# Latent attention layer and gated linear recurrent layer, both with memory attention

A Trainium2 kernel in Tile, and a series of changes to it. Each change is traced through the code, then its result is given.

The kernel keeps fp32 accuracy by splitting each operand into a high and a low F32R part and summing three TensorE products per term. The first layer runs twelve causal heads and four memory heads: `max_pass` and `mem_max` find each query's maximum, `neg_max_row` stores its negative as an extra contraction row, and `attn_unit` forms scores in PSUM banks 0 to 2, takes their Exp into SBUF and sums values in banks 3 and 4. `run_units` issues the score part of a unit ahead of the value part of older units, and generators such as `qk_proj` fill the gaps. The second layer walks `ORD` over six channel blocks of projection, convolution and scan, then multiplies each block by its Silu gate and projects the result. `load_w` streams weights through a small ring of tiles, and waits derived from the recorded tile accesses order the engines.

## The inputs

The reference program's inputs, by name, type and shape:

~~~text
x: float32 [1, 1024, 1024]
mem: float32 [1, 256, 1024]
positions: int32 [1, 1024]
mla_w_in: float32 [1, 1024, 1952]
mla_q_norm: float32 [1, 384]
mla_w_uq: float32 [1, 384, 1152]
mla_kv_norm: float32 [1, 256]
mla_w_ukv: float32 [1, 256, 1536]
lru_w_in: float32 [1, 1024, 2048]
lru_conv_w: float32 [1, 4, 768]
lru_conv_b: float32 [1, 768]
lru_w_rgate: float32 [1, 12, 64, 64]
lru_b_rgate: float32 [1, 768]
lru_w_igate: float32 [1, 12, 64, 64]
lru_b_igate: float32 [1, 768]
lru_lambda: float32 [1, 768]
w_mem_kv: float32 [2, 1024, 512]
w_out: float32 [2, 1024, 1024]
ln_g: float32 [2, 1024]
ln_b: float32 [2, 1024]
~~~

## The kernel

This version passes the check below. Parts that the changes do not touch are left out, as marked.

~~~python
import math
from contextlib import ExitStack
import numpy as np
import concourse.bass as bass
import concourse.tile as tile
from concourse import mybir
from concourse._compat import with_exitstack
F32 = mybir.dt.float32
F32R = mybir.dt.float32r
I32 = mybir.dt.int32
BF16 = mybir.dt.bfloat16
AF = mybir.ActivationFunctionType
ALU = mybir.AluOpType
AX = mybir.AxisListType
PSUM = bass.MemoryType.PSUM
DRAM = bass.MemoryType.DRAM
S = 1024
ALPHA = (2.0 * 2) ** 0.25
EPS = 1e-6
MAGIC = 12582912.0
INV_FREQ = [
    '0x1.0000000000000p+0', '0x1.1feb340000000p-1', '0x1.43d1360000000p-2', '0x1.6c310e0000000p-3',
# ... lines 23 to 26 left out
def _twopi_parts():
    rest, parts = 2.0 * math.pi, []
    for _ in range(4):
        e = math.floor(math.log2(rest))
        q = 2.0 ** (e - 11)
        p = math.floor(rest / q) * q
        parts.append(p)
        rest -= p
    return parts
@with_exitstack
def hybrid_kernel(ctx: ExitStack, tc: tile.TileContext, io):
    nc = tc.nc
    PE, ACT, DVE, POOL, SP = nc.tensor, nc.scalar, nc.vector, nc.gpsimd, nc.sync
    main = ctx.enter_context(tc.tile_pool(name="main", bufs=1))
    small = ctx.enter_context(tc.tile_pool(name="small", bufs=2))
    psum = ctx.enter_context(tc.tile_pool(name="psum", bufs=1, space=PSUM))
    dram = ctx.enter_context(tc.tile_pool(name="dram", bufs=1, space=DRAM))
    def open_pool(name, side="left"):
        p = tc.tile_pool(name=name, bufs=1, reuse_waits="tile", side=side)
        return p, p.__enter__()
    def close_pool(h):
        h[0].__exit__(None, None, None)
    ident = main.tile([128, 128], F32, name="ident")
    cmask = main.tile([128, 512], BF16, name="cmask")
    cmaskT = main.tile([128, 128], BF16, name="cmaskT")
    vecs = main.tile([128, 53], F32, name="vecs")
    R16 = main.tile([128, S], F32R, name="R16")
    R17 = main.tile([128, S], F32R, name="R17")
    GA = [main.tile([128, S], F32, name=f"GA{i}") for i in range(4)]
    Pf = [main.tile([128, 512], F32, name=f"Pf{i}") for i in range(4)]
    Of = [main.tile([128, S], F32, name=f"Of{i}") for i in range(2)]
    wf = [main.tile([128, S], F32, name=f"wf{i}") for i in range(2)]
    bank = [psum.tile([128, 512], F32, name=f"bank{i}") for i in range(8)]
    pr = open_pool("pr", "right")
    R = [pr[1].tile([128, S], F32R, name=f"R{i}") for i in range(12)]
    ph = [pr[1].tile([128, 512], F32R, name=f"ph{i}") for i in range(4)]
    pl = [pr[1].tile([128, 512], F32R, name=f"pl{i}") for i in range(4)]
    def f32(ap):
        return ap.bitcast(F32)
    def hi_copy(eng, out, in_):
        if eng is POOL:
            POOL.tensor_scalar(out=out, in0=in_, scalar1=1.0, scalar2=0.0, op0=ALU.mult, op1=ALU.add)
        elif eng is ACT:
            ACT.copy(out, in_)
        else:
            DVE.tensor_copy(out, in_)
    def split(src, hi, lo, eng):
        hi_copy(eng, hi, src)
        DVE.tensor_tensor(out=lo, in0=src, in1=f32(hi), op=ALU.subtract)
# ... lines 76 to 78 left out
    def wsplit(src, hi, lo):
        split(src, hi, lo, weng[0])
    def load_w(ap, n):
        j = wjob[0]
        wjob[0] += 1
        st = wf[j % 2][:, :n]
        SP.dma_start(st, ap)
        nb = len(ring["hi"])
        hi, lo = ring["hi"][j % nb], ring["lo"][j % nb]
        wsplit(st, hi[:, :n], lo[:, :n])
        return hi, lo
    def mm3(out, parts):
        n = len(parts)
        for i, (lh, ll, rh, rl) in enumerate(parts):
            PE.matmul(out, lh, rh, start=(i == 0), stop=False)
            PE.matmul(out, lh, rl, start=False, stop=False)
            PE.matmul(out, ll, rh, start=False, stop=(i == n - 1))
    def rsqrt(v, n, small, eng=None):
        i1 = small.tile([128, n], I32, tag=f"rq_i{n}", name="rq_i")
        y = small.tile([128, n], I32, tag=f"rq_y{n}", name="rq_y")
        t = small.tile([128, n], F32, tag=f"rq_t{n}", name="rq_t")
# ... lines 100 to 114 left out
    sm_h = tc.tile_pool(name="sma", bufs=3)
    sma = sm_h.__enter__()
    xh = [pa[1].tile([128, S], F32R, name=f"xh{k}") for k in range(8)]
    xl = [pa[1].tile([128, S], F32R, name=f"xl{k}") for k in range(8)]
    G = GA + [p0[1].tile([128, S], F32, tag=f"g{j}", name=f"GP{j}") for j in range(4)]
# ... lines 120 to 123 left out
    wstage = wf + Of + [pa[1].tile([128, 672], F32, name=f"ws{i}") for i in range(2)]
    def c_mm(s, k, ps):
        sl = slice(s * 128, (s + 1) * 128)
        for j, w in enumerate((384, 288)):
            out = ps[j][:, :w]
            PE.matmul(out, xh[k][:, sl], wch[k][j], start=(k == 0), stop=False)
            PE.matmul(out, xh[k][:, sl], wcl[k][j], start=False, stop=False)
            PE.matmul(out, xl[k][:, sl], wch[k][j], start=False, stop=(k == 7))
    def pair(i):
        return bank[2 * (i % 4)], bank[2 * (i % 4) + 1]
    krn = pa[1].tile([128, 8, 32], F32, name="krn")
    posi = pa[1].tile([128, 8], I32, name="posi")
    invf = pa[1].tile([128, 16], F32, name="invf")
    def x_load(k, a, b):
        SP.dma_start(G[k][:, a:b], io["xT"][k * 128:(k + 1) * 128, a:b])
    def x_split(k, a, b):
        split(G[k][:, a:b], xh[k][:, a:b], xl[k][:, a:b], ACT)
# ... lines 141 to 171 left out
    def c_finish(s, ps):
# ... lines 173 to 176 left out
        sq = sma.tile([128, 2], F32, tag="sq", name="sq")
        for j, (a, b) in enumerate(((0, 384), (384, 640))):
            ACT.activation(g[:, 640:640 + b - a], g[:, a:b], AF.Square, accum_out=sq[:, j:j + 1])
        v = sma.tile([128, 2], F32, tag="rms_v", name="rms_v")
# ... lines 181 to 192 left out
    def proj_T(ps, hi, lo, mh, ml, nk):
        for n in range(2):
            mm3(ps[n], [(hi[:, k * 128:(k + 1) * 128], lo[:, k * 128:(k + 1) * 128], mh(n)[k], ml(n)[k])
                        for k in range(nk)])
    qmem_d = [dram.tile([2, 2, 128, S], F32, name=f"qmem_d{i}") for i in range(2)]
    gate_d = dram.tile([4, 128, S], F32, name="gate_d")
    y_d = dram.tile([8, 128, S], F32, name="y_d")
    kr_d = dram.tile([2, 32, S], F32, name="kr_d")
    qr_d = dram.tile([3, 2, 128, S], F32, name="qr_d")
    psi = [3]
    def next_ps():
        psi[0] += 1
        return pair(psi[0])
    HALF = [slice(0, 512), slice(512, 1024)]
    def qmem_proj(layer, m, ap, mh, ml, thi, tlo, ps):
        hi, lo = load_w(ap, S)
        proj_T(ps, hi, lo, mh, ml, 8)
        for n, cs in enumerate(HALF):
            ACT.copy(thi[n], ps[n])
            DVE.tensor_tensor(out=tlo[n], in0=ps[n], in1=f32(thi[n]), op=ALU.subtract)
            SP.dma_start(qmem_d[layer][m, 0][:, cs], f32(thi[n]))
            SP.dma_start(qmem_d[layer][m, 1][:, cs], f32(tlo[n]))
# ... lines 215 to 217 left out
    ang = pa[1].tile([128, 8, 16], F32, name="ang")
    kk = pa[1].tile([128, 8, 16], F32, name="kk")
    kh = pa[1].tile([128, 8, 16], F32, name="kh")
    sn = pa[1].tile([128, 8, 16], F32, name="sn")
    cs_ = pa[1].tile([128, 8, 16], F32, name="cs")
    posf = pa[1].tile([128, 8], F32, name="posf")
# ... lines 224 to 238 left out
    kro = pa[1].tile([128, 8, 32], F32, name="kro")
    krt = pa[1].tile([128, 8, 16], F32, name="krt")
# ... lines 241 to 267 left out
    CT, ST = Of
# ... lines 269 to 281 left out
    SHUF = [(i + 16) % 32 for i in range(32)]
    def c_T(t, idx):
        return [x[idx] for x in t]
# ... lines 285 to 300 left out
    def gate0(m, hi, lo, ps):
        for n, cs in enumerate(HALF):
# ... lines 303 to 310 left out
            else:
                t = Pf[2 * (m % 2) + n]
                ACT.activation(t, ps[n], AF.Silu)
                SP.dma_start(gate_d[m - 4][:, cs], t)
    def run_all(g):
        for _ in g:
            pass
    for m in range(6):
        hi, lo = load_w(io["w0"][m], S)
        run_all(gate0(m, hi, lo, next_ps()))
        if 1 <= m <= 3:
            rope_proj(m - 1)
    def kr_rows(st):
        SP.dma_start(f32(st[0])[64:96, :], kr_d[0])
        SP.dma_start(f32(st[1])[64:96, :], kr_d[1])
        POOL.memset(f32(st[0])[96:97, :], 1.0)
    def rope_rows(h):
        r0 = (h % 4) * 32
        SP.dma_start(f32(sets[h % 4][2])[64:96, :], qr_d[h // 4, 0, r0:r0 + 32, :])
        SP.dma_start(f32(sets[h % 4][3])[64:96, :], qr_d[h // 4, 1, r0:r0 + 32, :])
    def evac_head(ps, h, which, cs):
        hi, lo = sets[h % 4][which:which + 2]
        src = ps[(h % 2) * 64:(h % 2 + 1) * 64, :]
        ACT.copy(hi[0:64, cs], src)
        DVE.tensor_tensor(out=lo[0:64, cs], in0=src, in1=f32(hi)[0:64, cs], op=ALU.subtract)
    def qk_mm(ps, hi, lo, which, cs):
        o, mh, ml, nk = (384, ckh, ckl, 2) if which == 0 else (0, cqh, cql, 3)
        mm3(ps, [(hi[:, o + k * 128:o + (k + 1) * 128], lo[:, o + k * 128:o + (k + 1) * 128],
                  mh[k][:, cs], ml[k][:, cs]) for k in range(nk)])
    mbank = [bank[5], bank[6], bank[7]]
    mi = [0]
    def next_m():
        mi[0] += 1
        return mbank[mi[0] % len(mbank)]
    rows = []
    DELAY = 3
    def flush_rows(force=False):
        for r in list(rows):
            r[0] -= 1
            if force or r[0] < 0:
                rows.remove(r)
                r[1]()
    def neg_max_row(mx, dst_row):
        nm = small.tile([128, 8], F32, tag="nm", name="nm")
        DVE.tensor_reduce(out=nm, in_=mx, axis=AX.X, op=ALU.max, negate=True)
        def row():
            ps = next_m()
            PE.transpose(ps[0:8, 0:128], nm, ident)
            nmt = small.tile([8, 128], F32R, tag="nmt", name="nmt", bufs=1)
            DVE.tensor_copy(nmt, ps[0:8, 0:128])
            SP.dma_start(f32(dst_row()).rearrange("o (a b) -> o a b", a=8), f32(nmt))
        rows.append([DELAY, row])
    def max_pass(h, halves=None):
        kh_, kl_, qh_, ql_ = sets[h % 4] if not halves else [None] * 4
        mx = small.tile([128, 8, 2], F32, tag="mx", name="mx")
        POOL.memset(mx, -3.0e38)
        for i in range(8):
            for a in range(0, (i + 1) * 128, 512):
                w = min(512, (i + 1) * 128 - a)
                out = next_m()[:, 0:w]
                if halves:
                    q, k = halves[2 + i // 4][0:96, i % 4 * 128:(i % 4 + 1) * 128], halves[a // 512][0:96, 0:w]
                else:
                    q, k = qh_[0:96, i * 128:(i + 1) * 128], kh_[0:96, a:a + w]
                PE.matmul(out, q, k, start=True, stop=True)
                if a + w == (i + 1) * 128:
                    DVE.tensor_tensor_reduce(out=out, in0=out, in1=cmask[:, 512 - w:512], scale=1.0, scalar=-3.0e38,
                                             op0=ALU.add, op1=ALU.max, accum_out=mx[:, i, a // 512:a // 512 + 1])
                else:
                    DVE.tensor_reduce(out=mx[:, i, a // 512:a // 512 + 1], in_=out, axis=AX.X, op=ALU.max)
                yield
        neg_max_row(mx, lambda: sets[h % 4][2][96:97, :])
        yield
    sets = [[p0[1].tile([128, S], F32R, tag=f"g{j}", name=f"st0_{j}") for j in range(4)]]
    kr_rows(sets[0])
    rope_rows(0)
    whi, wlo = load_w(io["wqk"][0], 640)
    gws = [load_w(io["w0"][6], S)]
    r1 = slice(32, 64)
    for n, cs in enumerate(HALF):
        SP.dma_start(f32(ph[n])[64:96, :], kr_d[0][:, cs])
        SP.dma_start(f32(ph[2 + n])[64:96, :], qr_d[0, 0, r1, cs])
    held = []
    for i, (which, n) in enumerate(((0, 0), (0, 1), (2, 0), (2, 1))):
        qk_mm(bank[i], whi, wlo, which, HALF[n])
        evac_head(bank[i], 0, which, HALF[n])
        ACT.copy(ph[i][0:64, :], bank[i][64:128, :])
        held.append((bank[i], 1, which, HALF[n]))
    gws.append(load_w(io["w0"][7], S))
    mbank[:] = [bank[6], bank[7]]
    for i in range(2):
        g = gate0(6 + i, *gws[i], (bank[4], bank[5]))
        for _ in range(0):
            next(g, None)
        flush_rows(True)
        for _ in max_pass(i, ph if i else None):
            for _ in range(3):
                next(g, None)
        run_all(g)
    mbank[:] = [bank[5], bank[6], bank[7]]
    sm_h.__exit__(None, None, None)
    close_pool(pa)
    pb = open_pool("pb")
    sets += [[pb[1].tile([128, S], F32R, name=f"st{i}_{j}") for j in range(4)] for i in range(1, 4)]
    VH = [pb[1].tile([128, 1040], F32R, name=f"VH{i}") for i in range(3)]
    VL = [pb[1].tile([128, 1040], F32R, name=f"VL{i}") for i in range(3)]
    den = pb[1].tile([128, S], F32, name="den")
    den_d = dram.tile([16, 2, S], F32, name="den_d")
    for st in sets[1:]:
        kr_rows(st)
    def vview(t):
        return t.rearrange("p (s e d) -> p s e d", s=8, e=2)
    for i in range(3):
        POOL.memset(f32(vview(VH[i]))[:, :, :, 64:65], 1.0)
        POOL.memset(f32(vview(VL[i]))[:, :, :, 64:65], 0.0)
    def qk_proj(p):
        hi, lo = load_w(io["wqk"][p], 640)
        for which in (0, 2):
            for cs in HALF:
                ps = next_m()
                qk_mm(ps, hi, lo, which, cs)
                for e in range(2):
                    evac_head(ps, 2 * p + e, which, cs)
                yield
    def v_proj(g):
        hi, lo = load_w(io["wuv"][g], 512)
        for s2 in range(4):
            ps = next_m()
            for s1 in range(2):
                s = s2 * 2 + s1
                sl = slice(s * 128, (s + 1) * 128)
                mm3(ps[:, s1 * 256:(s1 + 1) * 256],
                    [(ckh[k][:, sl], ckl[k][:, sl], hi[:, k * 256:(k + 1) * 256], lo[:, k * 256:(k + 1) * 256])
                     for k in range(2)])
            mv = ps.rearrange("p (s e d) -> p s e d", s=2, e=4)
            for pp in range(2):
                b = (2 * g + pp) % 3
                oh = vview(VH[b])[:, s2 * 2:s2 * 2 + 2, :, 0:64]
                ol = vview(VL[b])[:, s2 * 2:s2 * 2 + 2, :, 0:64]
                src = mv[:, :, 2 * pp:2 * pp + 2, :]
                ACT.copy(oh, src)
                DVE.tensor_tensor(out=ol, in0=src, in1=f32(oh), op=ALU.subtract)
            yield
    unit = [0]
    def attn_unit(scores, n, scale, blocks, pv, first, last, ops, post=None):
        u = unit[0]
        unit[0] += 1
        ps = bank[u % 3]
        pf, hi, lo = Pf[u % 4], ph[u % 4], pl[u % 4]
        def front():
            scores(ps)
            if len(blocks) == 2:
                z = ps[:, 0:512].rearrange("p (a b) -> p a b", b=128)[:, 0:4:3, :]
                DVE.tensor_tensor(out=z, in0=z, in1=cmaskT.unsqueeze(1).broadcast_to([128, 2, 128]), op=ALU.add)
            elif blocks:
                DVE.tensor_tensor(out=ps[:, 0:128], in0=ps[:, 0:128], in1=cmaskT, op=ALU.add)
            ACT.activation(pf[:, :n], ps[:, :n], AF.Exp, scale=scale)
            ACT.activation(hi[:, :n], ps[:, :n], AF.Exp, scale=scale)
            lo_eng = DVE if u % 4 == 0 else POOL
            lo_eng.tensor_tensor(out=lo[:, :n], in0=pf[:, :n], in1=f32(hi)[:, :n], op=ALU.subtract)
        def back():
            np_ = len(pv)
            for i, (vh, vl, c0, w, q0) in enumerate(pv):
                out = ops[0:65, q0:q0 + w]
                PE.matmul(out, vh, hi[:, c0:c0 + w], start=(first and i == 0), stop=False)
                PE.matmul(out, vl, hi[:, c0:c0 + w], start=False, stop=False)
            for i, (vh, vl, c0, w, q0) in enumerate(pv):
                out = ops[0:65, q0:q0 + w]
                PE.matmul(out, vh, lo[:, c0:c0 + w], start=False, stop=(last and i == np_ - 1))
            if post:
                post()
        return front, back
    def chain(*gens):
        for g in gens:
            yield from g
    pend = []
    def run_units(units, fills, ahead=3):
        done = [0] * len(fills)
        for i, (front, back) in enumerate(units):
            front()
            pend.append(back)
            for j, (gen, n, u0, u1) in enumerate(fills):
                target = n if i + 1 >= u1 else -(-n * (i + 1 - u0) // (u1 - u0))
                while done[j] < target:
                    done[j] += 1
                    next(gen, None)
                if i + 1 >= u1:
                    run_all(gen)
            flush_rows()
            if len(pend) > ahead:
                pend.pop(0)()
    def flush_units():
        while pend:
            pend.pop(0)()
    def finish_chunk(gt, e, c, ops):
        cs = slice(c * 512, (c + 1) * 512)
        y = gt[e * 64:(e + 1) * 64, cs]
        DVE.tensor_tensor(out=y, in0=ops[0:64, :], in1=y, op=ALU.mult)
        ACT.copy(den[32 * e:32 * e + 1, cs], ops[64:65, :])
    def finish_pair(gt, slot):
        rn = small.tile([128, 16], F32, tag="rn", name="rn")
        for e in range(2):
            SP.dma_start(rn[:, e * 8:(e + 1) * 8], den[32 * e:32 * e + 1, :].rearrange("o (a b) -> o a b", a=128))
        DVE.reciprocal(rn, rn)
        for e in range(2):
            SP.dma_start(den_d[slot, e].rearrange("(a b) -> a b", a=128), rn[:, e * 8:(e + 1) * 8])
        rec = Of[slot % 2]
        for e in range(2):
            SP.dma_start(rec[e * 64:(e + 1) * 64, :], den_d[slot, e:e + 1, :].broadcast_to([64, S]))
        POOL.tensor_tensor(out=gt, in0=gt, in1=rec, op=ALU.mult)
    SC = 1.0 / math.sqrt(96.0)
    def main_head(h):
        kh_, kl_, qh_, ql_ = sets[h % 4]
        p, e = h // 2, h % 2
        vh, vl = vview(VH[p % 3]), vview(VL[p % 3])
        gt = GA[p % 4]
        out_units = []
        for c in range(2):
            ops = bank[3 + c]
            units = [([(j, 0, 512, 0)], 512, []) for j in range(4 * c)]
            j = 4 * c
            units.append(([(j, 0, 512, 0)], 512, [0]))
            units.append(([(j + 1, 0, 384, 128), (j + 3, 384, 128, 384)], 512, [0, 384]))
            units.append(([(j + 2, 0, 256, 256)], 256, [0]))
            for ui, (tl, n, blocks) in enumerate(units):
                def scores(ps, tl=tl, c=c):
                    for (j, c0, w, q0) in tl:
                        ks = slice(j * 128, (j + 1) * 128)
                        qs = slice(c * 512 + q0, c * 512 + q0 + w)
                        out = ps[:, c0:c0 + w]
                        PE.matmul(out, kh_[0:96, ks], ql_[0:96, qs], start=True, stop=False)
                        PE.matmul(out, kl_[0:96, ks], qh_[0:96, qs], start=False, stop=False)
                        PE.matmul(out, kh_[0:97, ks], qh_[0:97, qs], start=False, stop=True)
                last = ui == len(units) - 1
                def post(c=c, ops=ops):
                    finish_chunk(gt, e, c, ops)
                    if c == 1 and e == 1:
                        finish_pair(gt, p)
                        SP.dma_start(y_d[p], gt)
                        if p < 4:
                            SP.dma_start(gt, gate_d[p])
                out_units.append(attn_unit(scores, n, SC, blocks,
                                           [(vh[:, j, e, :], vl[:, j, e, :], c0, w, q0) for (j, c0, w, q0) in tl],
                                           ui == 0, last, ops, post if last else None))
        return out_units
    weng[0] = ACT
    rope_rows(1)
    for a in held:
        evac_head(*a)
    flush_rows(True)
    run_all(v_proj(0))
    mem_d = dram.tile([4, 128, S], F32, name="mem_d")
    mTh = [R[k // 4][:, (k % 4) * 256:(k % 4 + 1) * 256] for k in range(8)]
    mTl = [R[2 + k // 4][:, (k % 4) * 256:(k % 4 + 1) * 256] for k in range(8)]
    def mem_load():
        for i in range(2):
            j = wjob[0]
            wjob[0] += 1
            SP.dma_start(wf[j % 2], io["memT"][i])
            wsplit(wf[j % 2], R[i], R[2 + i])
        yield
    def mem_kv(layer):
        KH, KL = (R[4], R[5]) if layer == 0 else (R[8], R[9])
        VmH, VmL = (R[6], R[7]) if layer == 0 else (R[0], R[1])
        pk = next_m()
        for m in range(2):
            hi, lo = load_w(io["wmk"][layer, m], S)
            out = pk[:, m * 256:(m + 1) * 256]
            mm3(out, [(hi[:, k * 128:(k + 1) * 128], lo[:, k * 128:(k + 1) * 128], mTh[k], mTl[k]) for k in range(8)])
            yield
        for e in range(2):
            src = pk[e * 64:(e + 1) * 64, 0:512].rearrange("p (m k) -> p m k", m=2)
            oh = KH[0:64, :].rearrange("p (m e k) -> p m e k", m=2, e=2)[:, :, e, :]
            ol = KL[0:64, :].rearrange("p (m e k) -> p m e k", m=2, e=2)[:, :, e, :]
            o2 = KH[64:128, :].rearrange("p (m e k) -> p m e k", m=2, e=2)[:, :, e, :]
            ACT.copy(oh, src)
            ACT.copy(o2, src)
# ... lines 588 to 591 left out
        for kt in range(2):
# ... lines 593 to 597 left out
            mm3(pv_[:, kt * 256:(kt + 1) * 256], parts)
            yield
        src = pv_.rearrange("p (t h d) -> p t h d", t=2, h=4)
        oh = VmH[:, 0:520].rearrange("p (t h d) -> p t h d", t=2, h=4)
# ... lines 602 to 606 left out
        if layer == 1:
            SP.dma_start(mem_d[0], f32(KH))
            SP.dma_start(mem_d[1, 0:65], f32(KL)[0:65, :])
            SP.dma_start(mem_d[2, :, 0:520], f32(VmH)[:, 0:520])
            SP.dma_start(mem_d[3, :, 0:520], f32(VmL)[:, 0:520])
    def mem_max(layer, m, q1, q2, KH):
        r0 = (m % 2) * 64
        SP.dma_start(f32(q1)[0:64, :], qmem_d[layer][m // 2, 0, r0:r0 + 64, :])
        SP.dma_start(f32(q1)[64:128, :], qmem_d[layer][m // 2, 1, r0:r0 + 64, :])
        SP.dma_start(f32(q2)[0:64, :], qmem_d[layer][m // 2, 0, r0:r0 + 64, :])
        mx = small.tile([128, 8, 2], F32, tag="mx", name="mx")
        POOL.memset(mx, -3.0e38)
        for i4 in range(4):
            ps = next_m()
            for i2 in range(2):
                i = i4 * 2 + i2
                PE.matmul(ps[:, i2 * 256:(i2 + 1) * 256],
                          q1[0:64, i * 128:(i + 1) * 128], KH[0:64, m * 256:(m + 1) * 256], start=True, stop=True)
            DVE.tensor_reduce(out=mx[:, i4 * 2:i4 * 2 + 2, 0:1], in_=ps.rearrange("p (a b) -> p a b", a=2),
                              axis=AX.X, op=ALU.max)
            yield
        neg_max_row(mx, lambda: q2[64:65, :])
        yield
    def mem_main(m, q1, q2, KH, KL, VmH, VmL, slot, gts):
        vh = VmH[:, 0:520].rearrange("p (t h d) -> p t h d", t=2, h=4)
        vl = VmL[:, 0:520].rearrange("p (t h d) -> p t h d", t=2, h=4)
        gt = gts[m // 2]
        out_units = []
        for c in range(2):
            ops = bank[3 + c]
            qs = slice(c * 512, (c + 1) * 512)
            for kt in range(2):
                def scores(ps, kt=kt, qs=qs):
                    ks = slice(m * 256 + kt * 128, m * 256 + (kt + 1) * 128)
                    PE.matmul(ps, KH[:, ks], q1[:, qs], start=True, stop=False)
                    PE.matmul(ps, KL[0:65, ks], q2[0:65, qs], start=False, stop=True)
                def post(c=c, ops=ops):
                    finish_chunk(gt, m % 2, c, ops)
                    if m % 2 == 1 and c == 1:
                        finish_pair(gt, slot + m // 2)
                        if slot == 6 and m == 1:
                            SP.dma_start(y_d[6], gt)
                out_units.append(attn_unit(scores, 512, 0.125, [], [(vh[:, kt, m, :], vl[:, kt, m, :], 0, 512, 0)],
                                           kt == 0, kt == 1, ops, post if kt == 1 else None))
        return out_units
    def load_wout(layer, tiles, woh, wol):
        for k in range(8):
            j = wjob[0]
            wjob[0] += 1
            hi, lo = tiles[2 * k][:, 0:S], tiles[2 * k + 1][:, 0:S]
            SP.dma_start(wf[j % 2], io["wout"][layer, k * 128:(k + 1) * 128, :])
            wsplit(wf[j % 2], hi, lo)
            woh.append(hi)
            wol.append(lo)
            yield
    MQ = [sets[m][2:4] for m in range(4)]
    mem0 = lambda m: mem_main(m, MQ[m][0], MQ[m][1], R[4], R[5], R[6], R[7], 6, [GA[2], GA[3]])
    woh, wol = [], []
    wt = [sets[0][0], sets[0][1], sets[1][0], sets[1][1], VH[0], VL[0], VH[1], VL[1],
          sets[2][0], sets[2][1], sets[3][0], sets[3][1], VH[2], VL[2], sets[0][2], sets[0][3]]
    wgen = load_wout(0, wt, woh, wol)
    def take(g, n):
        for _ in range(n):
            next(g, None)
            yield
    for p in range(6):
        units = main_head(2 * p) + main_head(2 * p + 1)
        fill, n = [], 0
        if p < 5:
            rope_rows(2 * p + 2)
            rope_rows(2 * p + 3)
            fill.append(qk_proj(p + 1))
            n += 4
            if p % 2 == 1:
                fill.append(v_proj((p + 1) // 2))
                n += 4
            fill += [max_pass(2 * p + 2), max_pass(2 * p + 3)]
# ... lines 684 to 698 left out
    h_d = dram.tile([S, S], F32, name="h_d")
    def out_proj(layer, woh, wol, xres, ymm, lnt, gt, bt, after, first, lag=0):
        late = []
        SP.dma_start(gt, io["ln_g"][layer:layer + 1, :].broadcast_to([128, S]))
# ... lines 703 to 705 left out
        def omm(out, y, k, ns):
            hi, lo = y
            PE.matmul(out, hi, woh[k][:, ns], start=(k == 0), stop=False)
            PE.matmul(out, hi, wol[k][:, ns], start=False, stop=False)
            PE.matmul(out, lo, woh[k][:, ns], start=False, stop=(k == 7))
# ... lines 711 to 743 left out
    def out_ln(s, ps, xres, lnt, gt, bt, w):
# ... lines 745 to 747 left out
        st = small.tile([128, nst, 6], F32, tag=f"bn{nst}", name="bn", bufs=2 if nst == 2 else 1)
# ... lines 749 to 753 left out
        mv = small.tile([128, 2], F32, tag="mv", name="mv")
        DVE.bn_aggr(mv, st)
        v = small.tile([128, 1], F32, tag="lnv", name="lnv")
# ... lines 757 to 766 left out
    HTh = [pht[1].tile([128, 8, 512], F32R, name=f"HTh{i}") for i in range(2)]
    HTl = [pht[1].tile([128, 8, 512], F32R, name=f"HTl{i}") for i in range(2)]
    hth = lambda n: [HTh[n][:, k, :] for k in range(8)]
    htl = lambda n: [HTl[n][:, k, :] for k in range(8)]
    def after0(s, h):
        SP.dma_start(h_d[s * 128:(s + 1) * 128, :], h)
        ps = pair(3)
        hs, sl = s // 4, slice((s % 4) * 128, (s % 4 + 1) * 128)
        for n in range(2):
            for k in range(4):
                PE.transpose(ps[n][:, k * 128:(k + 1) * 128], h[:, (n * 4 + k) * 128:(n * 4 + k + 1) * 128], ident)
            pv = ps[n].rearrange("p (k t) -> p k t", k=4)
            oh, ol = HTh[hs][:, n * 4:n * 4 + 4, sl], HTl[hs][:, n * 4:n * 4 + 4, sl]
            ACT.copy(oh, pv)
            DVE.tensor_tensor(out=ol, in0=pv, in1=f32(oh), op=ALU.subtract)
# ... lines 782 to 808 left out
    G1 = GA + [pc0[1].tile([128, S], F32, name=f"GB{i}") for i in range(4)]
    rg = [pc0[1].tile([128, S], F32R, name=f"rg{i}") for i in range(2)]
    ring["hi"], ring["lo"] = [R16, rg[0]], [R17, rg[1]]
    pc = open_pool("pc")
    U = [pc[1].tile([128, S + 4], F32, name=f"U{i}") for i in range(2)]
    XC = [pc[1].tile([128, S], F32, name=f"XC{i}") for i in range(2)]
    XH = [pc[1].tile([128, S], F32R, name=f"XH{i}") for i in range(2)]
    XL = [pc[1].tile([128, S], F32R, name=f"XL{i}") for i in range(2)]
    RR = [pc[1].tile([128, S], F32, name=f"RR{i}") for i in range(2)]
    II = [pc[1].tile([128, S], F32, name=f"II{i}") for i in range(2)]
    QH = pc[1].tile([128, S], F32R, name="QH")
    QL = pc[1].tile([128, S], F32R, name="QL")
    WGH = pc[1].tile([128, 1536], F32R, name="WGH")
    WGL = pc[1].tile([128, 1536], F32R, name="WGL")
# ... lines 823 to 827 left out
    CW, CB, BR, BI, LAM = 5, 29, 35, 41, 47
    cf = main.tile([128, 6], F32, name="cf")
    sa = small.tile([128, 6], F32, tag="sp_a", name="sp_a", bufs=1)
    sb = small.tile([128, 6], F32, tag="sp_b", name="sp_b", bufs=1)
    sc = small.tile([128, 6], F32, tag="sp_c", name="sp_c", bufs=1)
# ... lines 833 to 849 left out
    def lru_copy(t, ps):
        for n in range(2):
            ACT.copy(U[t % 2][:, 3 + n * 512:3 + (n + 1) * 512], ps[n])
    def lru_conv(t):
        b = t % 2
        up, xc = U[b], XC[b]
        DVE.tensor_scalar(out=xc, in0=up[:, 0:S], scalar1=vecs[:, CW + 4 * t:CW + 4 * t + 1],
                          scalar2=vecs[:, CB + t:CB + t + 1], op0=ALU.mult, op1=ALU.add)
        for j in range(1, 4):
            DVE.scalar_tensor_tensor(out=xc, in0=up[:, j:j + S], scalar=vecs[:, CW + 4 * t + j:CW + 4 * t + j + 1],
                                     in1=xc, op0=ALU.mult, op1=ALU.add)
        split(xc, XH[b], XL[b], POOL)
    def lru_rest(t):
        b = t % 2
        up, xc, rr, ii = U[b], XC[b], RR[b], II[b]
        for w, (dst, bias) in enumerate(((rr, BR), (ii, BI))):
            ps = pair(3 * (1 - w))
            o = t * 256 + w * 128
            proj_T(ps, WGH[:, o:o + 128], WGL[:, o:o + 128], lambda n: [XH[b][:, HALF[n]]],
                   lambda n: [XL[b][:, HALF[n]]], 1)
            for n, cs in enumerate(HALF):
                ACT.activation(dst[:, cs], ps[n], AF.Sigmoid, bias=vecs[:, bias + t:bias + t + 1])
        a = up[:, 4:S + 4]
        ACT.activation(a, rr, AF.Exp, scale=cf[:, t:t + 1])
        ACT.activation(rr, rr, AF.Tanh, scale=cf[:, t:t + 1])
        POOL.tensor_tensor(out=ii, in0=ii, in1=xc, op=ALU.mult)
        POOL.tensor_tensor(out=xc, in0=a, in1=a, op=ALU.mult)
        DVE.scalar_tensor_tensor(out=rr, in0=xc, scalar=1.0, in1=rr, op0=ALU.add, op1=ALU.mult)
        ACT.activation(rr, rr, AF.Sqrt, scale=-1.0)
        DVE.tensor_tensor(out=ii, in0=rr, in1=ii, op=ALU.mult)
        DVE.tensor_tensor_scan(out=G1[t], data0=a, data1=ii, initial=0.0, op0=ALU.mult, op1=ALU.add)
    psj = [0]
    def next_p():
        psj[0] += 1
        return pair(1 + (psj[0] - 1) % 2)
    def lru_u(t):
        hi, lo = load_w(io["w1"][t], S)
        ps = next_p()
        proj_T(ps, hi, lo, hth, htl, 8)
        u_ps.append(ps)
    ORD = 'c0 v0 c1 v1 r0 c2 q0 v2 r1 u3 c3 v3 r2 u4 c4 v4 r3 u5 c5 v5 r4 q1 r5'
    for it in ORD.split():
        t = int(it[1])
        if it[0] == 'c':
            lru_copy(t, u_ps[t])
        elif it[0] == 'v':
            lru_conv(t)
        elif it[0] == 'r':
            lru_rest(t)
        elif it[0] == 'u':
            lru_u(t)
        else:
            qmem_proj(1, t, io["w1"][14 + t], hth, htl, [QH[:, c] for c in HALF], [QL[:, c] for c in HALF], next_p())
    close_pool(pc)
    pd = open_pool("pd")
    qs_ = [[pd[1].tile([128, S], F32R, name=f"mq{i}_{j}") for j in range(2)] for i in range(4)]
    KH1 = pd[1].tile([128, S], F32R, name="KH1")
    KL1 = pd[1].tile([128, S], F32R, name="KL1")
    VH1 = pd[1].tile([128, 520], F32R, name="VH1")
    VL1 = pd[1].tile([128, 520], F32R, name="VL1")
    ph[:] = [pd[1].tile([128, 512], F32R, name=f"mph{i}") for i in range(4)]
    pl[:] = [pd[1].tile([128, 512], F32R, name=f"mpl{i}") for i in range(4)]
    den = pd[1].tile([128, S], F32, name="den1")
    SP.dma_start(f32(KH1), mem_d[0])
    SP.dma_start(f32(KL1)[0:65, :], mem_d[1, 0:65])
    SP.dma_start(f32(VH1), mem_d[2, :, 0:520])
    SP.dma_start(f32(VL1), mem_d[3, :, 0:520])
    gw = {}
    gorder = [6, 7, 0, 1, 2, 3, 4, 5]
    def gate_load(m):
        gw[m] = load_w(io["w1"][6 + m], S)
    def gate1(m):
        i = gorder.index(m)
        if i < 7:
            gate_load(gorder[i + 1])
        hi, lo = gw[m]
        ps = (bank[6], bank[7])
        for n, cs in enumerate(HALF):
            mm3(ps[n], [(hi[:, k * 128:(k + 1) * 128], lo[:, k * 128:(k + 1) * 128], hth(n)[k], htl(n)[k]) for k in range(8)])
            if m >= 6:
                ACT.activation(G1[m][:, cs], ps[n], AF.Silu)
            else:
                ACT.activation(ps[n], ps[n], AF.Silu)
                DVE.tensor_tensor(out=G1[m][:, cs], in0=ps[n], in1=G1[m][:, cs], op=ALU.mult)
            yield
    mbank[:] = bank[0:4]
    gate_load(6)
    run_all(gate1(6))
    run_all(mem_max(1, 0, qs_[0][0], qs_[0][1], KH1))
    flush_rows(True)
    run_all(gate1(7))
    run_all(mem_max(1, 1, qs_[1][0], qs_[1][1], KH1))
    flush_rows(True)
    mbank[:] = [bank[5]]
    mem1 = lambda m: mem_main(m, qs_[m][0], qs_[m][1], KH1, KL1, VH1, VL1, 8, G1[6:8])
    run_units(mem1(0) + mem1(1), [(chain(mem_max(1, 2, qs_[2][0], qs_[2][1], KH1), gate1(0),
                                         mem_max(1, 3, qs_[3][0], qs_[3][1], KH1), gate1(1)), 14, 0, 8)])
    run_units(mem1(2) + mem1(3), [(chain(gate1(2), gate1(3)), 4, 0, 8)])
    flush_units()
    close_pool(pd)
    pe = open_pool("pe")
    wt1 = [pe[1].tile([128, S], F32R, name=f"wo1_{i}") for i in range(16)]
    woh, wol = [], []
    g4 = gate1(4)
    next(g4)
    run_all(load_wout(1, wt1, woh, wol))
    run_all(g4)
    run_all(gate1(5))
    def after1(s, h):
        for cs in [slice(0, S)] if s < 7 else HALF:
            SP.dma_start(io["out"][s * 128:(s + 1) * 128, cs], h[:, cs])
    close_pool(pht)
    py = open_pool("py", "right")
    free = len(gw) % 2
    yh = [ring["hi"][free]] + [py[1].tile([128, S], F32R, name=f"yh{k}") for k in range(1, 8)]
    yl = [ring["lo"][free]] + [py[1].tile([128, S], F32R, name=f"yl{k}") for k in range(1, 8)]
    for k in range(8):
        split(G1[k], yh[k], yl[k], POOL if k % 2 else ACT)
    def ymm1(kh, s):
        sl = slice(s * 128, (s + 1) * 128)
        return [(yh[k][:, sl], yl[k][:, sl]) for k in range(kh * 4, kh * 4 + 4)]
    out_proj(1, woh, wol, h_d, ymm1, GA, Of[0], Of[1], after1, 2)
    close_pool(py)
    close_pool(pe)
    close_pool(pc0)
def layout(inputs):
    c = lambda a: np.ascontiguousarray(a)
    n = {k: np.asarray(v) for k, v in inputs.items()}
    def tiles(w, m0, nt):
        kk = w.shape[0] // 128
        t = w[:, m0:m0 + nt * 128].reshape(kk, 128, nt, 128)
        return c(t.transpose(2, 1, 0, 3).reshape(nt, 128, kk * 128))
    w0, w1 = n["mla_w_in"][0], n["lru_w_in"][0]
    uq = n["mla_w_uq"][0].reshape(384, 12, 96)
    ukv = n["mla_w_ukv"][0].reshape(256, 12, 128)
    uq_nope = uq[:, :, :64].reshape(384, 768)
    uk = ukv[:, :, :64].reshape(256, 768)
    wqk = np.concatenate([tiles(uq_nope, 0, 6), tiles(uk, 0, 6)], axis=2)
    wqr = tiles(uq[:, :, 64:].reshape(384, 384), 0, 3)
    uv = ukv[:, :, 64:].reshape(2, 128, 3, 256)
# ... lines 990 to 1015 left out
def kernel(**inputs):
# ... lines 1017 to 1022 left out
    for name, a in arrays.items():
        io[name] = nc.dram_tensor(name, a.shape, mybir.dt.from_np(a.dtype), kind="ExternalInput").ap()
    io["out"] = nc.dram_tensor("out", (S, S), F32, kind="ExternalOutput").ap()
# ... lines 1026 to 1030 left out
~~~

## The check

Each version is built for the chip and then run in the instruction-level simulator with its race detector on. The run must end, and the outputs must be finite and agree with the reference within bounds. A version can fail by a data race (a PSUM bank conflict among them), a semaphore race, a deadlock, NaN or inf, wrong values, a read of memory that it has not written, or a refusal by the build. The simulator fills memory that was never written with NaN and refuses most reads of bytes that still belong to an earlier tile. Tile gives a tile its slot at its first write; tiles of one tag take their slots in the order in which the code first writes them, while other ready work may be reordered; a deadlock over slots is found when the kernel is built.

## Change 1, to the kernel above

~~~diff
--- before.py
+++ after.py
@@ -365,8 +365,11 @@
         mx = small.tile([128, 8, 2], F32, tag="mx", name="mx")
         POOL.memset(mx, -3.0e38)
         for i in range(8):
-            for a in range(0, (i + 1) * 128, 512):
-                w = min(512, (i + 1) * 128 - a)
+            n = (i + 1) * 128
+            step = 320 if n == 640 and not halves else 512
+            for a in range(0, n, step):
+                w = min(step, n - a)
+                j = min(a, 512) // step
                 out = next_m()[:, 0:w]
                 if halves:
                     q, k = halves[2 + i // 4][0:96, i % 4 * 128:(i % 4 + 1) * 128], halves[a // 512][0:96, 0:w]
@@ -375,9 +378,9 @@
                 PE.matmul(out, q, k, start=True, stop=True)
                 if a + w == (i + 1) * 128:
                     DVE.tensor_tensor_reduce(out=out, in0=out, in1=cmask[:, 512 - w:512], scale=1.0, scalar=-3.0e38,
-                                             op0=ALU.add, op1=ALU.max, accum_out=mx[:, i, a // 512:a // 512 + 1])
+                                             op0=ALU.add, op1=ALU.max, accum_out=mx[:, i, j:j + 1])
                 else:
-                    DVE.tensor_reduce(out=mx[:, i, a // 512:a // 512 + 1], in_=out, axis=AX.X, op=ALU.max)
+                    DVE.tensor_reduce(out=mx[:, i, j:j + 1], in_=out, axis=AX.X, op=ALU.max)
                 yield
         neg_max_row(mx, lambda: sets[h % 4][2][96:97, :])
         yield
@@ -457,8 +460,14 @@
         unit[0] += 1
         ps = bank[u % 3]
         pf, hi, lo = Pf[u % 4], ph[u % 4], pl[u % 4]
-        def front():
-            scores(ps)
+        def front(older=None):
+            mm = [] if not older else older(True)
+            for i, f in enumerate(scores(ps)):
+                f()
+                if i >= 3 and mm:
+                    mm.pop(0)()
+            for f in mm:
+                f()
             if len(blocks) == 2:
                 z = ps[:, 0:512].rearrange("p (a b) -> p a b", b=128)[:, 0:4:3, :]
                 DVE.tensor_tensor(out=z, in0=z, in1=cmaskT.unsqueeze(1).broadcast_to([128, 2, 128]), op=ALU.add)
@@ -468,17 +477,24 @@
             ACT.activation(hi[:, :n], ps[:, :n], AF.Exp, scale=scale)
             lo_eng = DVE if u % 4 == 0 else POOL
             lo_eng.tensor_tensor(out=lo[:, :n], in0=pf[:, :n], in1=f32(hi)[:, :n], op=ALU.subtract)
-        def back():
+        def back(parts=False):
             np_ = len(pv)
-            for i, (vh, vl, c0, w, q0) in enumerate(pv):
-                out = ops[0:65, q0:q0 + w]
-                PE.matmul(out, vh, hi[:, c0:c0 + w], start=(first and i == 0), stop=False)
-                PE.matmul(out, vl, hi[:, c0:c0 + w], start=False, stop=False)
-            for i, (vh, vl, c0, w, q0) in enumerate(pv):
-                out = ops[0:65, q0:q0 + w]
-                PE.matmul(out, vh, lo[:, c0:c0 + w], start=False, stop=(last and i == np_ - 1))
+            mm = []
+            def add(i, st, mv, start, stop):
+                c0, w, q0 = pv[i][2:]
+                mm.append(lambda: PE.matmul(ops[0:65, q0:q0 + w], st, mv[:, c0:c0 + w], start=start, stop=stop))
+            for i in range(np_):
+                add(i, pv[i][0], hi, first and i == 0, False)
+                add(i, pv[i][1], hi, False, False)
+            for i in range(np_):
+                add(i, pv[i][0], lo, False, last and i == np_ - 1)
             if post:
-                post()
+                mm.append(post)
+            if parts:
+                return mm
+            for f in mm:
+                f()
+        front.small = len(pv) > 1
         return front, back
     def chain(*gens):
         for g in gens:
@@ -487,7 +503,10 @@
     def run_units(units, fills, ahead=3):
         done = [0] * len(fills)
         for i, (front, back) in enumerate(units):
-            front()
+            if len(pend) >= ahead and front.small:
+                front(pend.pop(0))
+            else:
+                front()
             pend.append(back)
             for j, (gen, n, u0, u1) in enumerate(fills):
                 target = n if i + 1 >= u1 else -(-n * (i + 1 - u0) // (u1 - u0))
@@ -537,10 +556,9 @@
                     for (j, c0, w, q0) in tl:
                         ks = slice(j * 128, (j + 1) * 128)
                         qs = slice(c * 512 + q0, c * 512 + q0 + w)
-                        out = ps[:, c0:c0 + w]
-                        PE.matmul(out, kh_[0:96, ks], ql_[0:96, qs], start=True, stop=False)
-                        PE.matmul(out, kl_[0:96, ks], qh_[0:96, qs], start=False, stop=False)
-                        PE.matmul(out, kh_[0:97, ks], qh_[0:97, qs], start=False, stop=True)
+                        for i, (k, q, r) in enumerate(((kh_, ql_, 96), (kl_, qh_, 96), (kh_, qh_, 97))):
+                            yield lambda: PE.matmul(ps[:, c0:c0 + w], k[0:r, ks], q[0:r, qs],
+                                                    start=(i == 0), stop=(i == 2))
                 last = ui == len(units) - 1
                 def post(c=c, ops=ops):
                     finish_chunk(gt, e, c, ops)
@@ -638,8 +656,8 @@
             for kt in range(2):
                 def scores(ps, kt=kt, qs=qs):
                     ks = slice(m * 256 + kt * 128, m * 256 + (kt + 1) * 128)
-                    PE.matmul(ps, KH[:, ks], q1[:, qs], start=True, stop=False)
-                    PE.matmul(ps, KL[0:65, ks], q2[0:65, qs], start=False, stop=True)
+                    yield lambda: PE.matmul(ps, KH[:, ks], q1[:, qs], start=True, stop=False)
+                    yield lambda: PE.matmul(ps, KL[0:65, ks], q2[0:65, qs], start=False, stop=True)
                 def post(c=c, ops=ops):
                     finish_chunk(gt, m % 2, c, ops)
                     if m % 2 == 1 and c == 1:
~~~

The change cuts the 640-column row of `max_pass` into two 320-column pieces, turns score and value matmuls into closures, and lets `run_units` issue an older unit's value matmuls among a two-block unit's scores. Two things are to be checked: whether each closure issues its matmul with its own operands, columns and flags, and whether both pieces reach separate columns of `mx` with the right mask.

`front` calls each closure while `scores` stands at its `yield`, so `c0`, `w`, `ks`, `qs`, `k`, `q`, `r` and `i` still hold that matmul's values. In `back`, `add` binds its parameters and its own `c0, w, q0` per call, and the list is consumed from the front, ending with `post`. A two-block unit has six score matmuls; older value matmuls enter after the fourth. Scores use `bank[u % 3]`, values bank 3 or 4, and a start flag clears written bits of its own bank only, as the PSUM page of the Trainium skill states. The older unit is `u - 3`, so its `ph` and `pl` index differs from `u % 4`. The early pop leaves two entries, the append makes three, and `len(pend) > ahead` stays false: each closure runs once, with its own operands.

For `i = 4` the pieces start at 0 and 320, giving `j` 0 and 320 // 320 = 1. Only the second ends at 640; it adds `cmask[:, 192:512]`, whose last 128 columns fall on keys 512 to 639. With `halves`, `step` stays 512. Both columns are filled correctly.

Verdict: it passes the check.

Result: the version passed the check.

## Change 2, to the kernel above

~~~diff
--- before.py
+++ after.py
@@ -887,7 +887,25 @@
         ps = next_p()
         proj_T(ps, hi, lo, hth, htl, 8)
         u_ps.append(ps)
-    ORD = 'c0 v0 c1 v1 r0 c2 q0 v2 r1 u3 c3 v3 r2 u4 c4 v4 r3 u5 c5 v5 r4 q1 r5'
+    gw = {}
+    gorder = [0, 6, 7, 1, 2, 3, 4, 5]
+    def gate_load(m):
+        gw[m] = load_w(io["w1"][6 + m], S)
+    def gate1(m, ps=None):
+        i = gorder.index(m)
+        if 0 < i < 7:
+            gate_load(gorder[i + 1])
+        hi, lo = gw[m]
+        ps = ps or (bank[6], bank[7])
+        for n, cs in enumerate(HALF):
+            mm3(ps[n], [(hi[:, k * 128:(k + 1) * 128], lo[:, k * 128:(k + 1) * 128], hth(n)[k], htl(n)[k]) for k in range(8)])
+            if m >= 6:
+                ACT.activation(G1[m][:, cs], ps[n], AF.Silu)
+            else:
+                ACT.activation(ps[n], ps[n], AF.Silu)
+                DVE.tensor_tensor(out=G1[m][:, cs], in0=ps[n], in1=G1[m][:, cs], op=ALU.mult)
+            yield
+    ORD = 'c0 v0 c1 v1 r0 c2 q0 v2 u3 r1 c3 v3 u4 r2 c4 v4 u5 r3 c5 v5 q1 r4 g0 r5'
     for it in ORD.split():
         t = int(it[1])
         if it[0] == 'c':
@@ -898,6 +916,9 @@
             lru_rest(t)
         elif it[0] == 'u':
             lru_u(t)
+        elif it[0] == 'g':
+            gate_load(t)
+            run_all(gate1(t, next_p()))
         else:
             qmem_proj(1, t, io["w1"][14 + t], hth, htl, [QH[:, c] for c in HALF], [QL[:, c] for c in HALF], next_p())
     close_pool(pc)
@@ -914,24 +935,6 @@
     SP.dma_start(f32(KL1)[0:65, :], mem_d[1, 0:65])
     SP.dma_start(f32(VH1), mem_d[2, :, 0:520])
     SP.dma_start(f32(VL1), mem_d[3, :, 0:520])
-    gw = {}
-    gorder = [6, 7, 0, 1, 2, 3, 4, 5]
-    def gate_load(m):
-        gw[m] = load_w(io["w1"][6 + m], S)
-    def gate1(m):
-        i = gorder.index(m)
-        if i < 7:
-            gate_load(gorder[i + 1])
-        hi, lo = gw[m]
-        ps = (bank[6], bank[7])
-        for n, cs in enumerate(HALF):
-            mm3(ps[n], [(hi[:, k * 128:(k + 1) * 128], lo[:, k * 128:(k + 1) * 128], hth(n)[k], htl(n)[k]) for k in range(8)])
-            if m >= 6:
-                ACT.activation(G1[m][:, cs], ps[n], AF.Silu)
-            else:
-                ACT.activation(ps[n], ps[n], AF.Silu)
-                DVE.tensor_tensor(out=G1[m][:, cs], in0=ps[n], in1=G1[m][:, cs], op=ALU.mult)
-            yield
     mbank[:] = bank[0:4]
     gate_load(6)
     run_all(gate1(6))
@@ -942,9 +945,9 @@
     flush_rows(True)
     mbank[:] = [bank[5]]
     mem1 = lambda m: mem_main(m, qs_[m][0], qs_[m][1], KH1, KL1, VH1, VL1, 8, G1[6:8])
-    run_units(mem1(0) + mem1(1), [(chain(mem_max(1, 2, qs_[2][0], qs_[2][1], KH1), gate1(0),
-                                         mem_max(1, 3, qs_[3][0], qs_[3][1], KH1), gate1(1)), 14, 0, 8)])
-    run_units(mem1(2) + mem1(3), [(chain(gate1(2), gate1(3)), 4, 0, 8)])
+    run_units(mem1(0) + mem1(1), [(chain(mem_max(1, 2, qs_[2][0], qs_[2][1], KH1), gate1(1),
+                                         mem_max(1, 3, qs_[3][0], qs_[3][1], KH1), gate1(2)), 14, 0, 8)])
+    run_units(mem1(2) + mem1(3), [(gate1(3), 2, 0, 8)])
     flush_units()
     close_pool(pd)
     pe = open_pool("pe")
~~~

The change moves the `gate1` helpers above the `ORD` loop, runs gate 0 inside that loop, and reorders `ORD`, `gorder` and the later gate calls to match. Two things are to be checked: whether each gate is loaded before use and applied exactly once to a finished `G1[m]`, and whether the new `ORD` keeps every `next_p()` bank pair, `U` and `XC` intact until its last reader.

Item `g0` calls `gate_load(0)`, then `gate1(0, next_p())`; 0 has index 0 in `gorder`, so nothing further is loaded. After the loop `gate_load(6)` runs, and `gate1` of 6, 7, 1, 2, 3, 4 loads 7, 1, 2, 3, 4, 5. `load_w` alternates two ring tiles, so each load lands on a tile whose weights were already consumed. The first chain has 5 + 2 + 5 + 2 = 14 steps and `gate1(3)` has 2. `r0` scans into `G1[0]` before `g0`, and `r1` to `r5` precede the later gates. Every gate is loaded first and applied once.

`next_p()` serves `q0`, `u3`, `u4`, `u5`, `q1`, `g0`, alternating banks 2, 3 and 4, 5. `c3` reads its pair before `u5` takes it, `c4` before `q1`, `c5` before `g0`; `qmem_proj` empties its own pair, and `lru_rest` uses banks 6, 7, 0, 1. `U` and `XC` alternate by `t % 2`: `c2 v2` follow `r0`, `c3 v3` follow `r1`, `c4 v4` follow `r2`, `c5 v5` follow `r3`. Each buffer survives its last reader.

Verdict: it passes the check.

Result: the version passed the check.

## Change 3, on top of change 1

~~~diff
--- before.py
+++ after.py
@@ -905,7 +905,25 @@
         ps = next_p()
         proj_T(ps, hi, lo, hth, htl, 8)
         u_ps.append(ps)
-    ORD = 'c0 v0 c1 v1 r0 c2 q0 v2 r1 u3 c3 v3 r2 u4 c4 v4 r3 u5 c5 v5 r4 q1 r5'
+    gw = {}
+    gorder = [0, 6, 7, 1, 2, 3, 4, 5]
+    def gate_load(m):
+        gw[m] = load_w(io["w1"][6 + m], S)
+    def gate1(m, ps=None):
+        i = gorder.index(m)
+        if 0 < i < 7:
+            gate_load(gorder[i + 1])
+        hi, lo = gw[m]
+        ps = ps or (bank[6], bank[7])
+        for n, cs in enumerate(HALF):
+            mm3(ps[n], [(hi[:, k * 128:(k + 1) * 128], lo[:, k * 128:(k + 1) * 128], hth(n)[k], htl(n)[k]) for k in range(8)])
+            if m >= 6:
+                ACT.activation(G1[m][:, cs], ps[n], AF.Silu)
+            else:
+                ACT.activation(ps[n], ps[n], AF.Silu)
+                DVE.tensor_tensor(out=G1[m][:, cs], in0=ps[n], in1=G1[m][:, cs], op=ALU.mult)
+            yield
+    ORD = 'c0 v0 c1 v1 r0 c2 q0 v2 u3 r1 c3 v3 u4 r2 c4 v4 u5 r3 c5 v5 q1 r4 g0 r5'
     for it in ORD.split():
         t = int(it[1])
         if it[0] == 'c':
@@ -916,6 +934,9 @@
             lru_rest(t)
         elif it[0] == 'u':
             lru_u(t)
+        elif it[0] == 'g':
+            gate_load(t)
+            run_all(gate1(t, next_p()))
         else:
             qmem_proj(1, t, io["w1"][14 + t], hth, htl, [QH[:, c] for c in HALF], [QL[:, c] for c in HALF], next_p())
     close_pool(pc)
~~~

The change adds `gw`, `gorder`, `gate_load` and `gate1` above the `ORD` loop, reorders `ORD` and runs gate 0 there, leaving the later definitions and gate calls as they were. Two things are to be checked: whether each `G1[m]` with `m` below 6 is multiplied by its gate exactly once, and whether the reordered `ORD` keeps each `next_p()` bank pair intact until its last reader.

`r0` scans into `G1[0]` early in `ORD`. Item `g0` then calls `gate_load(0)` and `gate1(0, next_p())`, whose `DVE.tensor_tensor(out=G1[m][:, cs], in0=ps[n], in1=G1[m][:, cs], op=ALU.mult)` covers both halves, so `G1[0]` already holds the recurrence times its Silu gate. After the loop the kernel's own `gw = {}`, `gorder = [6, 7, 0, 1, 2, 3, 4, 5]` and `gate1` rebind the names. `gate1(7)` has index 1 and loads gate 0 afresh, and the first `chain(...)` runs `gate1(0)` from `HTh` and those weights. `G1[0]` is multiplied a second time, while blocks 1 to 5 get one factor each.

The bank pairs are in order: `next_p()` alternates banks 2, 3 and 4, 5 over `q0`, `u3`, `u4`, `u5`, `q1`, `g0`, and `c3`, `c4`, `c5` read theirs before `u5`, `q1`, `g0` reuse them.

`split(G1[k], yh[k], yl[k], POOL if k % 2 else ACT)` carries the squared gate of block 0 into `out_proj(1, ...)`. All 128 channels of that block carry the extra factor at every token, and the finite result departs from the reference.

Verdict: it gives wrong values.

Result: the version gave wrong values.

~~~text
output 0 (1, 1024, 1024): relative error 6.307e-01 (under 2e-2 is asked for); farthest at (0, 550, 325): 0.9592778086662292 for -13.84717082977295
~~~

## Change 4, on top of change 2

~~~diff
--- before.py
+++ after.py
@@ -945,9 +945,9 @@
     flush_rows(True)
     mbank[:] = [bank[5]]
     mem1 = lambda m: mem_main(m, qs_[m][0], qs_[m][1], KH1, KL1, VH1, VL1, 8, G1[6:8])
-    run_units(mem1(0) + mem1(1), [(chain(mem_max(1, 2, qs_[2][0], qs_[2][1], KH1), gate1(1),
-                                         mem_max(1, 3, qs_[3][0], qs_[3][1], KH1), gate1(2)), 14, 0, 8)])
-    run_units(mem1(2) + mem1(3), [(gate1(3), 2, 0, 8)])
+    run_units(mem1(0) + mem1(1), [(chain(mem_max(1, 2, qs_[2][0], qs_[2][1], KH1), gate1(0),
+                                         mem_max(1, 3, qs_[3][0], qs_[3][1], KH1), gate1(1)), 14, 0, 8)])
+    run_units(mem1(2) + mem1(3), [(chain(gate1(2), gate1(3)), 4, 0, 8)])
     flush_units()
     close_pool(pd)
     pe = open_pool("pe")
~~~

The change makes the two `run_units` calls after the `ORD` loop run gates 0 and 1, then gates 2 and 3, in place of gates 1 and 2, then gate 3. Two things are to be checked: whether `G1[0]` is multiplied by its gate exactly once over the whole kernel, and whether the ring tiles in `gw[m]` still hold gate `m`'s weights whenever `gate1(m)` reads them.

In the version it starts from, `ORD` holds `g0`, which runs `gate_load(0)` and `gate1(0, next_p())` after `r0` has scanned into `G1[0]`. That call multiplies both halves of `G1[0]` by the Silu of gate 0. The changed `chain(...)` calls `gate1(0)` again, and its `DVE.tensor_tensor` multiplies the same tile a second time. `G1[0]` receives two factors instead of one.

The ring has two entries, `[R16, rg[0]]` and `[R17, rg[1]]`, and `load_w` picks by `j % nb`. Let gate 0 be job J. Gate 6 is J + 1, gate 7 is J + 2, loaded by `gate1(6)`, and gate 1 is J + 3, loaded by `gate1(7)`. J + 2 has the parity of J, so the tiles in `gw[0]` now hold gate 7. The second `gate1(0)` has index 0, fails `0 < i < 7` and reloads nothing.

The surplus factor is thus the Silu of gate 7's projection, the stale weights acting inside the surplus call. Gates 1 to 5 still read their own weights. Block 0 enters `out_proj(1, ...)` with finite but wrong values.

Verdict: it gives wrong values.

Result: the version gave wrong values.

~~~text
output 0 (1, 1024, 1024): relative error 3.343e-01 (under 2e-2 is asked for); farthest at (0, 258, 30): 8.380182266235352 for -5.067058086395264
~~~
